# Regrouped per-sample state-update matmuls in PSUM rounds, and full-height operands for the sample-output matmuls of the retention heads

A Trainium2 kernel in Tile, reviewed for correctness before it was run.

## The reference

~~~python
import math
import jax, jax.numpy as jnp
from jax import lax
import numpy as np
D_MODEL = 2048
BATCH = 1
SEQ = 256
DEPTH = 1
DEC_BATCH = 8
DEC_SEQ = 8
PAST_LEN = 2048
PAGE_SIZE = 128
MIX_WIDTH = D_MODEL
RET_HEADS = 4
RET_DK = 256
RET_DV = 256
RET_WIDTH = RET_HEADS * RET_DV
RET_CHUNK = 128
ROPE_BASE = 10000.0
POOL_WINDOWS = (2, 4, 8, 16)
POOL_GROUPS = len(POOL_WINDOWS)
POOL_WIDTH = MIX_WIDTH - RET_WIDTH
POOL_GC = POOL_WIDTH // POOL_GROUPS
POOL_BUF = max(POOL_WINDOWS) - 1
D_FF = int(math.ceil(8 * D_MODEL / 3 / 256) * 256)
IN_WIDTH = 2 * RET_HEADS * RET_DK + 2 * RET_WIDTH + POOL_WIDTH
EPS = 1e-6
kernel_name = "hybrid_retention_pool_decoder_step"
def rms_norm(x, w):
    xf = x.astype(jnp.float32)
    y = xf * lax.rsqrt(jnp.mean(xf * xf, axis=-1, keepdims=True) + EPS)
    return (y * w.astype(jnp.float32)).astype(x.dtype)
def rope(x, pos):
    d = x.shape[-1]
    inv_freq = 1.0 / (ROPE_BASE ** (jnp.arange(0, d, 2, dtype=jnp.float32) / d))
    ang = pos[:, None] * inv_freq[None, :]
    cos = jnp.cos(ang)[None, :, None, :]
    sin = jnp.sin(ang)[None, :, None, :]
    x1, x2 = x[..., : d // 2], x[..., d // 2:]
    return jnp.concatenate([x1 * cos - x2 * sin, x2 * cos + x1 * sin], axis=-1)
def retention_chunk(S, qkv, log_gamma):
    q, k, v = qkv
    C = q.shape[2]
    idx = jnp.arange(C, dtype=jnp.float32)
    diff = idx[:, None] - idx[None, :]
    lg = log_gamma[:, None, None]
    decay = jnp.where(diff[None] >= 0, jnp.exp(jnp.maximum(diff[None], 0.0) * lg), 0.0)
    scores = jnp.einsum('bhid,bhjd->bhij', q, k) * decay[None]
    o_inner = jnp.einsum('bhij,bhje->bhie', scores, v)
    q_dec = jnp.exp((idx[None, :] + 1.0) * log_gamma[:, None])
    o_cross = jnp.einsum('bhid,bhde->bhie', q, S) * q_dec[None, :, :, None]
    k_dec = jnp.exp((C - 1.0 - idx[None, :]) * log_gamma[:, None])
    S_new = jnp.exp(C * log_gamma)[None, :, None, None] * S + jnp.einsum(
        'bhjd,bhje->bhde', k * k_dec[None, :, :, None], v)
    return S_new, o_inner + o_cross
def retention(q, k, v, S0):
    B, H, L, dk = q.shape
    dv = v.shape[-1]
    log_gamma = jnp.log(1.0 - 2.0 ** (-5.0 - jnp.arange(H, dtype=jnp.float32)))
    C = RET_CHUNK if L % RET_CHUNK == 0 else L
    n = L // C
    def to_chunks(t):
        return t.reshape(B, H, n, C, t.shape[-1]).transpose(2, 0, 1, 3, 4)
    S_fin, o = lax.scan(lambda S, c: retention_chunk(S, c, log_gamma), S0,
                        (to_chunks(q), to_chunks(k), to_chunks(v)))
    o = o.transpose(1, 2, 0, 3, 4).reshape(B, H, L, dv)
    return o, S_fin
def multiscale_pool(u, buf, start):
    B, L, _ = u.shape
    xp = jnp.concatenate([buf.astype(jnp.float32), u.astype(jnp.float32)], axis=1)
    cs = jnp.concatenate([jnp.zeros((B, 1, POOL_WIDTH), jnp.float32),
                          jnp.cumsum(xp, axis=1)], axis=1)
    pos = start + jnp.arange(L, dtype=jnp.float32)
    outs = []
    for g, w in enumerate(POOL_WINDOWS):
        sl = slice(g * POOL_GC, (g + 1) * POOL_GC)
        hi = cs[:, POOL_BUF + 1:POOL_BUF + 1 + L, sl]
        lo = cs[:, POOL_BUF + 1 - w:POOL_BUF + 1 - w + L, sl]
        cnt = jnp.minimum(pos + 1.0, float(w))[None, :, None]
        outs.append((hi - lo) / cnt)
    mean = jnp.concatenate(outs, axis=-1)
    pooled = mean - u.astype(jnp.float32)
    new_buf = xp[:, -POOL_BUF:, :]
    return pooled, new_buf
def hybrid_layer(x, S0, pool_buf, start, norm_mix_pre, norm_mix_post, w_in, ret_norm_w,
                 w_pool, pool_scale, w_out, norm_ffn_pre, norm_ffn_post, w_gate, w_up, w_down):
    B, L, _ = x.shape
    pos = start + jnp.arange(L, dtype=jnp.float32)
    h = rms_norm(x, norm_mix_pre)
    proj = h @ w_in
    o1 = RET_HEADS * RET_DK
    o2 = 2 * o1
    o3 = o2 + RET_WIDTH
    o4 = o3 + RET_WIDTH
    q = proj[..., :o1].astype(jnp.float32).reshape(B, L, RET_HEADS, RET_DK)
    k = proj[..., o1:o2].astype(jnp.float32).reshape(B, L, RET_HEADS, RET_DK)
    v = proj[..., o2:o3].astype(jnp.float32).reshape(B, L, RET_HEADS, RET_DV)
    g = proj[..., o3:o4]
    u = proj[..., o4:]
    q = rope(q, pos)
    k = rope(k, pos) * (RET_DK ** -0.5)
    o, S_new = retention(q.transpose(0, 2, 1, 3), k.transpose(0, 2, 1, 3),
                         v.transpose(0, 2, 1, 3), S0.astype(jnp.float32))
    o = o.transpose(0, 2, 1, 3)
    o = o * lax.rsqrt(jnp.mean(o * o, axis=-1, keepdims=True) + EPS)
    o = o * ret_norm_w.astype(jnp.float32).reshape(RET_HEADS, RET_DV)
    ret_out = (jax.nn.silu(g.astype(jnp.float32)) * o.reshape(B, L, RET_WIDTH)).astype(x.dtype)
    pooled, new_buf = multiscale_pool(u, pool_buf, start)
    pooled = pooled.astype(x.dtype).reshape(B, L, POOL_GROUPS, POOL_GC)
    pool_out = jnp.einsum('blgc,gcd->blgd', pooled, w_pool).reshape(B, L, POOL_WIDTH) * pool_scale
    mix = jnp.concatenate([ret_out, pool_out.astype(x.dtype)], axis=-1) @ w_out
    x = x + rms_norm(mix, norm_mix_post)
    hf = rms_norm(x, norm_ffn_pre)
    ff = (jax.nn.silu(hf @ w_gate) * (hf @ w_up)) @ w_down
    x = x + rms_norm(ff, norm_ffn_post)
    return x, S_new, new_buf
def setup_inputs(seed: int = 0) -> dict:
    key = jax.random.key(seed)
    ks = jax.random.split(key, 20)
    f32 = jnp.float32
    def nrm(k, shape, scale):
        return jax.random.normal(k, shape, f32) * scale
    return {
        "x_prompt": nrm(ks[0], (BATCH, SEQ, D_MODEL), 1.0),
        "x_sample": nrm(ks[1], (DEC_BATCH, DEC_SEQ, D_MODEL), 1.0),
        "state_ret": nrm(ks[2], (DEC_BATCH, RET_HEADS, RET_DK, RET_DV), 0.1),
        "state_pool": nrm(ks[3], (DEC_BATCH, POOL_BUF, POOL_WIDTH), 1.0),
        "norm_mix_pre": 1.0 + nrm(ks[4], (D_MODEL,), 0.02),
        "norm_mix_post": 1.0 + nrm(ks[5], (D_MODEL,), 0.02),
        "w_in": nrm(ks[6], (D_MODEL, IN_WIDTH), D_MODEL ** -0.5),
        "ret_norm_w": 1.0 + nrm(ks[7], (RET_WIDTH,), 0.02),
        "w_pool": nrm(ks[8], (POOL_GROUPS, POOL_GC, POOL_GC), POOL_GC ** -0.5),
        "pool_scale": 1.0 + nrm(ks[9], (POOL_WIDTH,), 0.02),
        "w_out": nrm(ks[10], (MIX_WIDTH, D_MODEL), MIX_WIDTH ** -0.5),
        "norm_ffn_pre": 1.0 + nrm(ks[11], (D_MODEL,), 0.02),
        "norm_ffn_post": 1.0 + nrm(ks[12], (D_MODEL,), 0.02),
        "w_gate": nrm(ks[13], (D_MODEL, D_FF), D_MODEL ** -0.5),
        "w_up": nrm(ks[14], (D_MODEL, D_FF), D_MODEL ** -0.5),
        "w_down": nrm(ks[15], (D_FF, D_MODEL), D_FF ** -0.5),
    }
def reference(x_prompt, x_sample, state_ret, state_pool, norm_mix_pre, norm_mix_post, w_in,
              ret_norm_w, w_pool, pool_scale, w_out, norm_ffn_pre, norm_ffn_post,
              w_gate, w_up, w_down):
    weights = (norm_mix_pre, norm_mix_post, w_in, ret_norm_w, w_pool, pool_scale, w_out,
               norm_ffn_pre, norm_ffn_post, w_gate, w_up, w_down)
    yp = x_prompt
    Sp = jnp.zeros((BATCH, RET_HEADS, RET_DK, RET_DV), jnp.float32)
    bp = jnp.zeros((BATCH, POOL_BUF, POOL_WIDTH), x_prompt.dtype)
    for _ in range(DEPTH):
        yp, Sp, bp = hybrid_layer(yp, Sp, bp, 0.0, *weights)
    ys = x_sample
    Ss, bs = state_ret, state_pool
    for _ in range(DEPTH):
        ys, Ss, bs = hybrid_layer(ys, Ss, bs, float(PAST_LEN), *weights)
    new_ret_prompt = Sp.astype(x_prompt.dtype)
    new_pool_prompt = bp.astype(x_prompt.dtype)
    new_ret_sample = Ss.astype(state_ret.dtype)
    new_pool_sample = bs.astype(state_pool.dtype)
    return (yp, ys, new_ret_prompt, new_pool_prompt, new_ret_sample, new_pool_sample)
_drawn_inputs = setup_inputs
def setup_inputs(seed=0):
    import zlib
    import numpy as np
    out = dict(_drawn_inputs(seed))
    spreads = {}
    factors = {'norm_mix_post': 3.322,
     'ret_norm_w': 6.109,
     'pool_scale': 4.177,
     'norm_ffn_pre': 3.485,
     'norm_ffn_post': 5.024}
    for name, (base, spread) in spreads.items():
        noise = np.random.default_rng([zlib.crc32(name.encode()), seed]).standard_normal(out[name].shape)
        drawn = base * np.exp(spread * noise) if base else spread * noise
        out[name] = __import__('jax').numpy.asarray(drawn.astype(out[name].dtype))
    for name, factor in factors.items():
        out[name] = (out[name] * factor).astype(out[name].dtype)
    return out
~~~

## The kernel before

This version passed the check below.

~~~python
from contextlib import ExitStack
import numpy as np
import concourse.bass as bass
import concourse.tile as tile
from concourse import mybir
from concourse.masks import make_identity
from concourse._compat import with_exitstack
F32 = mybir.dt.float32
F32R = mybir.dt.float32r
AF = mybir.ActivationFunctionType
ALU = mybir.AluOpType
PSUM = bass.MemoryType.PSUM
P = 128
D = 2048
KT = D // P
T = 320
TP = 256
TS = 64
NB = 8
NS = 8
H = 4
DK = 256
FF = 5632
EPS = 1e-6
WINDOWS = (2, 4, 8, 16)
PB = 15
SEG = PB + NS
EXT = PB + TP + NB * SEG
N_IN = 10
N_GU = 22
WIDE = 2
PHASES = (6, 5, 6, 5)
AHEAD = (2, 3)
WARM = 11
N_POOL = 2
N_ADDED = 5
RAW = 4
FINE = 2
VEC = {}
_at = 0
for _n, _w in (("mix_pre", 16), ("mix_post", 16), ("ffn_pre", 16), ("ffn_post", 16), ("ret_w", 8), ("pool_s", 8)):
    VEC[_n] = (_at, _w)
    _at += _w
N_VEC = _at
CON = {}
_at = 0
for _n, _w in (("mask_s", 4 * TS), ("kdec", 8), ("kdec_s", 4), ("qdec", 4), ("sel", TS), ("rcnt", 4 * PB)):
    CON[_n] = (_at, _w)
    _at += _w
N_CON = _at
def _constants():
    f32 = np.float32
    inv_freq = f32(1) / (10000.0 ** (np.arange(0, DK, 2, dtype=np.float64) / DK)).astype(f32)
    pos = np.concatenate([np.arange(TP), np.repeat(2048 + np.arange(NS), NB)]).astype(f32)
    ang = (inv_freq[:, None] * pos[None, :]).astype(f32).astype(np.float64)
    trig = np.concatenate([np.cos(ang), np.sin(ang)], axis=1).astype(f32)
    con = np.zeros((P, N_CON), np.float64)
    mask = np.zeros((H, P, P + TP), np.float64)
    lg = np.log(1.0 - 2.0 ** (-5.0 - np.arange(H)))
    ks = DK ** -0.5
    j = np.arange(P)[:, None]
    i = np.arange(TP)[None, :]
    for h in range(H):
        mask[h, :, P:] = np.where(i >= j, np.exp((i - j) * lg[h]), 0.0) * ks
        a = CON["mask_s"][0] + TS * h
        sj = np.arange(TS)[:, None]
        si = np.arange(TS)[None, :]
        ok = (sj % NB == si % NB) & (si >= sj)
        con[:TS, a : a + TS] = np.where(ok, np.exp((si - sj) // NB * lg[h]), 0.0) * ks
        for t in range(2):
            con[:, CON["kdec"][0] + 2 * h + t] = np.exp((TP - 1 - (np.arange(P) + P * t)) * lg[h]) * ks
        con[:TS, CON["kdec_s"][0] + h] = np.exp((NS - 1 - np.arange(TS) // NB) * lg[h]) * ks
        con[:16, CON["qdec"][0] + h] = np.exp((np.arange(16) % NS + 1) * lg[h])
    r = np.arange(P)
    con[r, CON["sel"][0] + r % NS * NB + r // 16] = 1.0
    for g, w in enumerate(WINDOWS):
        a = CON["rcnt"][0] + PB * g
        con[:, a : a + PB] = 1.0 / np.minimum(np.arange(PB) + 1, w)[None, :]
    decay = [float(np.exp(NS * x)) for x in lg]
    return trig, con.astype(f32), mask.astype(f32), decay
@with_exitstack
def layer_kernel(ctx, tc, x, vec, trig, con, mask, pool_in, s_ret, w_in, w_pool, w_out, w_gu, w_dn,
                 y, o_rp, o_pp, o_rs, o_ps, decay):
    nc = tc.nc
    const = ctx.enter_context(tc.tile_pool(name="const", bufs=1))
    slots = ctx.enter_context(tc.tile_pool(name="slots", bufs=1))
    wp = ctx.enter_context(tc.tile_pool(name="wp", bufs=4))
    keep = ctx.enter_context(tc.tile_pool(name="keep", bufs=1))
    dram = ctx.enter_context(tc.tile_pool(name="dram", bufs=4, space=bass.MemoryType.DRAM))
    psm = ctx.enter_context(tc.tile_pool(name="psm", bufs=5, space=PSUM))
    psa = ctx.enter_context(tc.tile_pool(name="psa", bufs=3, space=PSUM))
    vec_t = const.tile([P, N_VEC], F32, name="vec_t")
    nc.gpsimd.dma_start(out=vec_t, in_=vec)
    con_t = const.tile([P, N_CON], F32, name="con_t")
    ones = const.tile([P, P], F32, name="ones")
    nc.vector.memset(ones, 1.0)
    eps_t = const.tile([P, 1], F32, name="eps_t")
    nc.vector.memset(eps_t, EPS)
    ident = const.tile([P, P], F32, name="ident")
    make_identity(nc, ident)
    first = const.tile([P, 1], F32, name="first")
    def col(name, i, p=P):
        a = VEC[name][0] + i
        return vec_t[:p, a : a + 1]
    def cst(name, lo, n, p=P):
        a = CON[name][0] + lo
        return con_t[:p, a : a + n]
    def aux(name):
        return psa.tile([P, 512], F32, tag="aux", name=name)
    def keep_warm(n, name):
        ps = aux(f"warm_{name}")
        for i in range(n):
            nc.tensor.matmul(ps[:, :P], ones, ones, start=True, stop=True)
    def block(dtype, tag, name, width, **kw):
        flat = wp.tile([P, 2 * 512], dtype, tag=tag, name=f"{tag[1:] if tag[0] == 'w' else tag}_{name}", **kw)
        return flat[:, : 2 * width].rearrange("p (k x) -> p k x", k=2)
    def halves(src, name, step=2, between=None):
        hi = block(F32R, "whi", name, src.shape[2])
        lo = block(F32R, "wlo", name, src.shape[2])
        for k in range(0, 2, step):
            ks = slice(k, k + step)
            nc.scalar.copy(hi[:, ks], src[:, ks])
            if between:
                between()
            nc.vector.tensor_tensor(lo[:, ks], src[:, ks], hi[:, ks].bitcast(F32), op=ALU.subtract)
        return hi, lo
    def mm3(ps, w, x_, start, stop):
        (wh, wl), (xh, xl) = w, x_
        nc.tensor.matmul(ps, wh, xh, start=start, stop=False)
        nc.tensor.matmul(ps, wh, xl, start=False, stop=False)
        nc.tensor.matmul(ps, wl, xh, start=False, stop=stop)
    def mm2(ps, w, xh, start):
        nc.tensor.matmul(ps, w[0], xh, start=start, stop=False)
        nc.tensor.matmul(ps, w[1], xh, start=False, stop=False)
    queue, raws, parts = [], {}, {}
    at = dict(load=0, split=0, use=0, ahead=AHEAD[0])
    def next_weights(between=None):
        at["use"] += 1
        prepare(between)
        return parts.pop(at["use"] - 1)
    def prepare(between=None):
        while at["split"] < min(at["use"] + at["ahead"], len(queue)):
            while at["load"] < min(at["split"] + RAW, len(queue)):
                n = at["load"]
                src, name, before, _ = queue[n]
                raws[n] = block(F32, "raw", name, src.shape[2], bufs=RAW)
                step = 1 if n < FINE else 2
                for k in range(0, 2, step):
                    if before:
                        before(k, step)
                    at["last"] = nc.sync.dma_start(out=raws[n][:, k : k + step], in_=src[:, k : k + step])
                at["load"] += 1
            n = at["split"]
            if queue[n][3]:
                queue[n][3]()
            parts[n] = halves(raws.pop(n), queue[n][1], 1 if n < FINE else 2, between)
            at["split"] += 1
    def spread(stages, n):
        done = 0
        for c in range(n):
            while done * (n - 1) < len(stages) * (c + 1) and done < len(stages):
                stages[done]()
                done += 1
            yield
    def project(xh, xl, kts, name, stages=(), feed=None, late=0, blocks=4):
        accs = [psm.tile([P, 512], F32, tag="acc", name=f"acc_{name}_{b}") if b < 5 else aux(f"acc_{name}_{b}")
                for b in range(blocks)]
        n = len(kts) // 2
        steps = spread(stages, n)
        rest = []
        for c in range(n):
            ws = [next_weights(feed and (lambda: feed(c)))]
            if blocks > 4:
                ws.append(next_weights())
            pairs = [(b, k) for b in range(blocks) for k in range(2)]
            if c < late:
                pairs.sort(key=lambda bk: bk[1])
            for i, (b, k) in enumerate(pairs):
                hi, lo = ws[b // 4]
                bs = slice(b % 4 * P, b % 4 * P + P)
                kt = kts[2 * c + k]
                group = dict(start=c == 0 and k == 0, stop=c == n - 1 and k == 1)
                if c >= late:
                    mm3(accs[b][:, :T], (hi[:, k, bs], lo[:, k, bs]), (xh[:, kt, :], xl[:, kt, :]), **group)
                    continue
                mm2(accs[b][:, :T], (hi[:, k, bs], lo[:, k, bs]), xh[:, kt, :], start=group["start"])
                rest.append((accs[b][:, :T], hi[:, k, bs], xl[:, kt, :]))
                if i % blocks == blocks - 1 or i == len(pairs) - 1:
                    while rest:
                        nc.tensor.matmul(*rest.pop(0), start=False, stop=group["stop"])
            next(steps)
        return [a[:, :T] for a in accs]
    def rsqrt(alloc, out, total, width, name):
        y0, a = alloc(f"y0_{name}"), alloc(f"a_{name}")
        nc.scalar.activation(y0, total, AF.Abs_reciprocal_sqrt, scale=1.0 / width)
        nc.vector.tensor_tensor(a, y0, y0, op=ALU.mult)
        nc.vector.scalar_tensor_tensor(a, total, -0.5 / width, a, op0=ALU.mult, op1=ALU.mult)
        nc.vector.scalar_tensor_tensor(out, a, 1.5, y0, op0=ALU.add, op1=ALU.mult)
    def add_eps(out, acc, sq, width):
        nc.vector.scalar_tensor_tensor(out, acc, EPS * width / P, sq, op0=ALU.add, op1=ALU.add)
    late = {}
    def slot(i, dtype, name, n=KT):
        return slots.tile([P, n, T], dtype, tag=f"s{i}", name=name)
    xw_h = slot(0, F32R, "xw_h")
    xw_l = slot(1, F32R, "xw_l")
    mi_h = slot(2, F32R, "mi_h")
    mi_l = slot(3, F32R, "mi_l")
    hf_order = [6, 7, 0, 1, 2, 3, 4, 5]
    hf_kts = [2 * c + k for c in hf_order for k in range(2)]
    order = list(range(2 * H)) + [14, 15, 12, 13, 10, 11, 8, 9]
    with ExitStack() as ret_ctx:
        rp = ret_ctx.enter_context(tc.tile_pool(name="rp", bufs=1))
        def t320(name):
            return rp.tile([P, T], F32, tag="t320", name=name, bufs=4)
        def t640(name):
            return rp.tile([P, 2, T], F32, tag="t640", name=name, bufs=5)
        def s_raw(name):
            return rp.tile([P, 4, DK], F32, tag="s_raw", name=name, bufs=4)
        def ext(flat):
            return flat[:, : 2 * EXT].rearrange("p (a e) -> p a e", a=2)
        ssq = rp.tile([P, 2, 2, T], F32R, tag="cat_q", name="ssq").bitcast(F32)[:, 0]
        xts = {}
        def x_load(c, k, step):
            if k == 0:
                flat = s_raw(f"xt_{c}").rearrange("p a e -> p (a e)")
                xts[c] = flat[:, : 2 * T].rearrange("p (a t) -> p a t", a=2)
            eng = nc.scalar if c < FINE else nc.sync
            ins = eng.dma_start(out=xts[c][:, k : k + step], in_=x[:, 2 * c + k : 2 * c + k + step, :]).ins
            if c == FINE - 1 and k == 2 - step:
                with tc.issue_after(ins):
                    nc.scalar.activation(first, eps_t, AF.Abs_reciprocal_sqrt)
        def x_split(c):
            xt = xts.pop(c)
            for k in range(2):
                kt = 2 * c + k
                if c >= FINE:
                    nc.scalar.mul(xw_h[:, kt, :], xt[:, k, :], col("mix_pre", kt))
                else:
                    nc.vector.tensor_scalar(xw_h[:, kt, :], xt[:, k, :], col("mix_pre", kt), None, op0=ALU.mult)
                nc.vector.scalar_tensor_tensor(xw_l[:, kt, :], xt[:, k, :], col("mix_pre", kt),
                                               xw_h[:, kt, :].bitcast(F32), op0=ALU.mult, op1=ALU.subtract)
            if c == 0:
                nc.scalar.activation(ssq, xt, AF.Square)
            else:
                nc.scalar.activation(xt, xt, AF.Square)
                if c == 1:
                    add_eps(ssq, ssq, xt, D / 2)
                else:
                    nc.vector.tensor_tensor(ssq, ssq, xt, op=ALU.add)
        for g in [*range(2 * H), 2 * H + 1, 2 * H]:
            for c in range(8):
                queue.append((w_in[g, c], f"in{g}_{c}", (lambda k, step, c=c: x_load(c, k, step)) if g == 0 else None,
                              (lambda c=c: x_split(c)) if g == 0 else None))
        def x_again(i):
            if i == 0:
                late["x_t"] = slot(1, F32, "x_t")
            with tc.issue_after(at["last"].ins):
                nc.sync.dma_start(out=late["x_t"][:, 2 * i : 2 * i + 2], in_=x[:, 2 * i : 2 * i + 2])
        for og in range(4):
            for c in range(8):
                i = 8 * og + c - 12
                queue.append((w_out[og, order[2 * c] // 2], f"wo{og}_{c}",
                              (lambda k, step, i=i: x_again(i)) if 0 <= i < KT // 2 else None, None))
        g0 = 0
        for ph, ng in enumerate(PHASES):
            if ph == 0:
                rest = w_gu[WIDE].rearrange("c p (u k) x -> u c p (k x)", u=WIDE)
                for u in range(WIDE):
                    for c in hf_order:
                        queue.append((w_gu[u, c], f"gu{u}_{c}", None, None))
                        queue.append((rest[u, c].rearrange("p (k x) -> p k x", k=2), f"gu{u}_{c}r", None, None))
            g1 = g0 if ph else WIDE + 1
            queue += [(w_gu[g, c], f"gu{g}_{c}", None, None) for g in range(g1, g0 + ng) for c in hf_order]
            queue += [(w_dn[og, g0 + c], f"dn{ph}_{og}_{c}", None, None) for og in range(4) for c in range(ng)]
            g0 += ng
        r_x = rp.tile([P, T], F32, name="r_x")
        p_prompt = rp.tile([P, 8, PB], F32, name="p_prompt")
        cs = rp.tile([P, T], F32, name="cs")
        sn = rp.tile([P, T], F32, name="sn")
        def x_norm():
            tot = aux("tot_x")
            for k in range(2):
                nc.tensor.matmul(tot[:, :T], ones, ssq[:, k], start=k == 0, stop=k == 1)
            trig_t = t640("trig_t")
            with tc.issue_after(at["last"].ins):
                nc.sync.dma_start(out=trig_t, in_=trig)
            rsqrt(t320, r_x, tot[:, :T], D, "x")
            nc.vector.tensor_tensor(cs, trig_t[:, 0, :], r_x, op=ALU.mult)
            nc.vector.tensor_tensor(sn, trig_t[:, 1, :], r_x, op=ALU.mult)
        def rope(pq, pk, name):
            tmp, out = [], []
            for i, (p1, p2) in enumerate((pq, pk)):
                r = t640(f"{name}_r{i}")
                a1, a2 = t320(f"{name}_a{i}"), t320(f"{name}_b{i}")
                nc.vector.tensor_tensor(r[:, 0], p1, cs, op=ALU.mult)
                nc.vector.tensor_tensor(a1, p1, sn, op=ALU.mult)
                nc.vector.tensor_tensor(a2, p2, sn, op=ALU.mult)
                nc.vector.tensor_tensor(r[:, 1], p2, cs, op=ALU.mult)
                tmp.append((r, a1, a2))
            for i, (r, a1, a2) in enumerate(tmp):
                nc.vector.tensor_tensor(r[:, 0], r[:, 0], a2, op=ALU.subtract)
                nc.vector.tensor_tensor(r[:, 1], r[:, 1], a1, op=ALU.add)
                cat = rp.tile([P, 2, 2, T], F32R, tag=f"cat_{'qk'[i]}", name=f"{name}_cat{i}")
                nc.scalar.copy(cat[:, :, 0, :], r)
                nc.vector.tensor_tensor(cat[:, :, 1, :], r, cat[:, :, 0, :].bitcast(F32), op=ALU.subtract)
                out.append((r, cat))
            return out
        s_raws, kept_state = {}, {}
        def s_load(n):
            if n < 4 * H:
                s_raws[n] = s_raw(f"s_raw{n}")
                nc.gpsimd.dma_start(out=s_raws[n], in_=s_ret[n // 4, n % 4])
        def split2(hi, lo, src):
            nc.scalar.copy(hi, src)
            nc.vector.tensor_tensor(lo, src, hi.bitcast(F32), op=ALU.subtract)
        def split2_scaled(hi, lo, src, scale):
            nc.scalar.mul(hi, src, scale)
            nc.vector.scalar_tensor_tensor(lo, src, scale, hi.bitcast(F32), op0=ALU.mult, op1=ALU.subtract)
        def cross(h, bp, q_s, x_d):
            raw = s_raws[4 * h + bp]
            hi, lo = halves(raw.rearrange("p (k x) e -> p k (x e)", k=2), f"s{h}_{bp}")
            ps = aux(f"cr{h}_{bp}")
            for b in range(2):
                for t in range(2):
                    for n_, s_ in enumerate((lo, hi)):
                        nc.tensor.matmul(ps[:16, b * DK : b * DK + DK],
                                         q_s[:, t, 2 * bp + b].rearrange("p s j -> p (s j)"),
                                         s_[:, b, t * DK : t * DK + DK],
                                         start=t == 0 and n_ == 0, stop=t == 1 and n_ == 1)
            cr = rp.tile([16, 2, DK], F32, tag="cr", name=f"cr_sb{h}_{bp}")
            nc.scalar.mul(cr, ps[:16].rearrange("p (b e) -> p b e", b=2), cst("qdec", h, 1, 16))
            nc.gpsimd.dma_start(out=x_d[2 * bp : 2 * bp + 2].rearrange("b r e -> r b e"), in_=cr)
        def head(h, accs_qk, project_vg):
            (q_r, q_c), (k_r, k_c) = rope(accs_qk[:2], accs_qk[2:], f"qk{h}")
            msk = rp.tile([P, 384], F32, tag="msk", name=f"msk{h}")
            if h:
                nc.gpsimd.dma_start(out=msk, in_=mask[h])
            else:
                with tc.issue_after(at["last"].ins):
                    nc.sync.dma_start(out=msk, in_=mask[h])
            x_d = dram.tile([NB, 16, DK], F32, tag="x_d", name=f"x_d{h}")
            kv_d = dram.tile([4, NS, NB, 2, DK], F32R, tag="kv_d", name=f"kv_d{h}")
            smp = rp.tile([TS, 2, 2, DK], F32R, tag="smp", name=f"smp{h}")
            ktok = keep.tile([P, 2, 2, DK], F32R, tag="ktok", name=f"ktok{h}")
            q_s = rp.tile([P, 2, NB, 2, NS], F32R, tag="q_s", name=f"q_s{h}")
            sd = rp.tile([P, 2, TP], F32, tag="st", name=f"sd{h}")
            sd_h = rp.tile([P, 2, TP], F32R, tag="sd_h", name=f"sd_h{h}")
            sd_l = rp.tile([P, 2, TP], F32R, tag="sd_l", name=f"sd_l{h}")
            sds = rp.tile([TS, TS], F32, tag="sds", name=f"sds{h}")
            def k_tokens():
                ps = aux(f"tpk{h}")
                for t in range(2):
                    for e in range(2):
                        nc.tensor.transpose(ps[:, t * DK + e * P : t * DK + e * P + P],
                                            k_r[:, e, t * P : t * P + P], ident)
                for t in range(2):
                    split2_scaled(ktok[:, 0, t], ktok[:, 1, t], ps[:, t * DK : t * DK + DK], cst("kdec", 2 * h + t, 1))
            def scores():
                ps = aux(f"sc{h}")
                for jt in range(2):
                    js = slice(jt * P, jt * P + P)
                    for t in range(2):
                        mm3(ps[:, jt * TP : jt * TP + TP], (k_c[:, t, 0, js], k_c[:, t, 1, js]),
                            (q_c[:, t, 0, :TP], q_c[:, t, 1, :TP]), start=t == 0, stop=t == 1)
                for jt in range(2):
                    nc.vector.tensor_tensor(sd[:, jt], ps[:, jt * TP : jt * TP + TP],
                                            msk[:, P * (1 - jt) : P * (1 - jt) + TP], op=ALU.mult)
                split2(sd_h, sd_l, sd)
            def k_sample():
                ps = aux(f"tps{h}")
                for e in range(2):
                    nc.tensor.transpose(ps[:TS, e * P : e * P + P], k_r[:, e, TP:T], ident)
                split2_scaled(smp[:, 1, 0], smp[:, 1, 1], ps[:TS, :DK], cst("kdec_s", h, 1, TS))
                for t in range(2):
                    qt = q_r[:, t, TP:].rearrange("p (j b) -> p b j", b=NB)
                    split2(q_s[:, t, :, 0], q_s[:, t, :, 1], qt)
            def sample_scores():
                ps = aux(f"scs{h}")
                for t in range(2):
                    mm3(ps[:TS, :TS], (k_c[:, t, 0, TP:T], k_c[:, t, 1, TP:T]),
                        (q_c[:, t, 0, TP:T], q_c[:, t, 1, TP:T]), start=t == 0, stop=t == 1)
                nc.vector.tensor_tensor(sds, ps[:TS, :TS], cst("mask_s", TS * h, TS, TS), op=ALU.mult)
            if h == 0:
                s_load(2)
                s_load(3)
            accs = project_vg([k_sample, k_tokens, scores, sample_scores] +
                              [lambda bp=bp: cross(h, bp, q_s, x_d) for bp in range(3)])
            v_t = t640(f"v_t{h}")
            g_t = t640(f"g_t{h}")
            for e in range(2):
                nc.vector.tensor_tensor(v_t[:, e, :], accs[e], r_x, op=ALU.mult)
            for e in range(2):
                nc.vector.tensor_tensor(g_t[:, e, :], accs[2 + e], r_x, op=ALU.mult)
            nc.scalar.activation(g_t, g_t, AF.Silu)
            vtok = keep.tile([P, 2, 2, DK], F32R, tag="vtok", name=f"vtok{h}")
            vs_f = rp.tile([TS, DK], F32, tag="vs_f", name=f"vs_f{h}")
            o_t = t640(f"o_t{h}")
            kv = rp.tile([P, 2, 2, DK], F32R, tag="kv", name=f"kv{h}")
            def v_sample():
                ps = aux(f"tvs{h}")
                for e in range(2):
                    nc.tensor.transpose(ps[:TS, e * P : e * P + P], v_t[:, e, TP:T], ident)
                nc.vector.tensor_copy(vs_f, ps[:TS, :DK])
                split2(smp[:, 0, 0], smp[:, 0, 1], ps[:TS, :DK])
                for q in range(4):
                    both = smp.rearrange("p a s e -> p (a s) e")[:, q % 2 : 3 + q // 2 : 2 + q // 2 - q % 2]
                    nc.gpsimd.dma_start(out=kv_d[q].rearrange("j b a e -> (j b) a e"), in_=both)
                for bp in range(4):
                    kv_load(bp)
            def kv_load(bp):
                nc.gpsimd.dma_start(out=kv[32 * bp : 32 * bp + 32],
                                    in_=kv_d.rearrange("q j b a e -> (q j) b a e")[:, 2 * bp : 2 * bp + 2])
            def v_tokens():
                ps = aux(f"tpv{h}")
                for t in range(2):
                    for e in range(2):
                        nc.tensor.transpose(ps[:, t * DK + e * P : t * DK + e * P + P],
                                            v_t[:, e, t * P : t * P + P], ident)
                split2(vtok[:, 0], vtok[:, 1], ps.rearrange("p (t e) -> p t e", t=2))
            def outputs():
                po = aux(f"o{h}")
                for e in range(2):
                    es = slice(e * P, e * P + P)
                    for jt in range(2):
                        mm3(po[:, e * TP : e * TP + TP], (vtok[:, 0, jt, es], vtok[:, 1, jt, es]),
                            (sd_h[:, jt], sd_l[:, jt]), start=jt == 0, stop=jt == 1)
                nc.scalar.copy(o_t[:, :, :TP], po.rearrange("p (e t) -> p e t", e=2))
            def new_state(bp):
                raw, ks = s_raws.pop(4 * h + bp), slice(32 * bp, 32 * bp + 32)
                for b in range(2):
                    ps = aux(f"ns{h}_{bp}_{b}")
                    for t in range(2):
                        nc.tensor.matmul(ps[:, t * DK : t * DK + DK], kv[ks, b, 1, t * P : t * P + P], kv[ks, b, 0, :],
                                         start=True, stop=True)
                    sl = raw[:, 2 * b : 2 * b + 2, :]
                    nc.vector.scalar_tensor_tensor(sl, sl, decay[h], ps.rearrange("p (t e) -> p t e", t=2),
                                                   op0=ALU.mult, op1=ALU.add)
                nc.gpsimd.dma_start(out=o_rs[h, bp], in_=raw)
                s_load(4 * h + bp + 4)
            def sample_outputs():
                cx = rp.tile([P, DK], F32, tag="cx", name=f"cx{h}")
                nc.gpsimd.dma_start(out=cx, in_=x_d.rearrange("b r e -> (b r) e"))
                ps = aux(f"os{h}")
                for e in range(2):
                    es = slice(e * P, e * P + P)
                    nc.tensor.matmul(ps[:, e * TS : e * TS + TS], vs_f[:, es], sds, start=True, stop=False)
                    nc.tensor.matmul(ps[:, e * TS : e * TS + TS], cx[:, es], cst("sel", 0, TS), start=False, stop=True)
                nc.scalar.copy(o_t[:, :, TP:], ps[:, : 2 * TS].rearrange("p (e t) -> p e t", e=2))
            def gate():
                sq = t640(f"osq{h}")
                nc.scalar.activation(sq, o_t, AF.Square)
                ps = aux(f"on{h}")
                add_eps(sq[:, 0], sq[:, 0], sq[:, 1], DK)
                nc.tensor.matmul(ps[:, :T], ones, sq[:, 0], start=True, stop=True)
                r_o = t320(f"r_o{h}")
                rsqrt(t320, r_o, ps[:, :T], DK, f"o{h}")
                for e in range(2):
                    nc.vector.scalar_tensor_tensor(o_t[:, e], o_t[:, e], col("ret_w", 2 * h + e), r_o,
                                                   op0=ALU.mult, op1=ALU.mult)
                nc.vector.tensor_tensor(o_t, o_t, g_t, op=ALU.mult)
                split2(mi_h[:, 2 * h : 2 * h + 2], mi_l[:, 2 * h : 2 * h + 2], o_t)
            if h == H - 1:
                kept_state.update(ktok=ktok, vtok=vtok)
            state = [lambda: final_state(h, ktok, vtok, rp)()] if h < H - 1 else []
            return [v_sample, v_tokens, outputs] + state + [lambda: cross(h, 3, q_s, x_d)] + [
                lambda bp=bp: new_state(bp) for bp in range(4)] + [sample_outputs, gate]
        def final_state(h, ktok, vtok, pool):
            ps = aux(f"st{h}")
            for e in range(2):
                es = slice(e * P, e * P + P)
                for t in range(2):
                    mm3(ps[:, e * DK : e * DK + DK], (ktok[:, 0, t, es], ktok[:, 1, t, es]),
                        (vtok[:, 0, t], vtok[:, 1, t]), start=t == 0, stop=t == 1)
            def store():
                st = pool.tile([P, 2, DK], F32, tag="st", name=f"st_sb{h}")
                nc.scalar.copy(st, ps.rearrange("p (t e) -> p t e", t=2))
                nc.gpsimd.dma_start(out=o_rp[h].rearrange("(t p) e -> p t e", p=P), in_=st)
            return store
        def pool_group(gp, accs):
            stages = []
            for g_ in (1, 0):
                g = 2 * gp + g_
                ue = ext(s_raw(f"ue{g}").rearrange("p a e -> p (a e)"))
                us = ue[:, :, PB + TP :].rearrange("p e (b s) -> p e b s", s=SEG)
                nc.gpsimd.memset(ue[:, :, :PB], 0.0)
                for e in range(2):
                    nc.scalar.copy(us[:, e, :, :PB], p_state[g][:, e])
                    nc.vector.tensor_tensor(ue[:, e, PB : PB + TP], accs[2 * g_ + e][:, :TP], r_x[:, :TP], op=ALU.mult)
                    nc.vector.tensor_tensor(us[:, e, :, PB:], accs[2 * g_ + e][:, TP:].rearrange("p (j b) -> p b j", b=NB),
                                            r_x[:, TP:].rearrange("p (j b) -> p b j", b=NB), op=ALU.mult)
                stages += pool_stages(g, ue, us)
            return stages
        def pool_stages(g, ue, us):
            w = WINDOWS[g]
            st = {}
            def windows():
                gs = slice(2 * g, 2 * g + 2)
                nc.scalar.copy(p_prompt[:, gs], ue[:, :, TP : PB + TP])
                for e in range(2):
                    nc.scalar.copy(p_state[g][:, e], us[:, e, :, NS:])
                nc.gpsimd.dma_start(out=o_pp[:, gs], in_=p_prompt[:, gs])
                nc.gpsimd.dma_start(out=o_ps[:, gs], in_=p_state[g])
                raw = rp.tile([P, 2, TP], F32, tag="st", name=f"wp{g}").rearrange("p a e -> p (a e)")
                nc.gpsimd.dma_start(out=raw, in_=w_pool[g])
                cur, step, lo_ = ue, 1, 0
                while step < w:
                    shape, tag = ([P, 2, 2, T], "cat_k") if step in (1, 4) else ([P, 2, 2, DK], "kv")
                    flat = rp.tile(shape, F32R, tag=tag, name=f"uw{g}_{step}").bitcast(F32)
                    nx = ext(flat.rearrange("p a s e -> p (a s e)"))
                    lo_ += step
                    nc.vector.tensor_tensor(nx[:, :, lo_:], cur[:, :, lo_:], cur[:, :, lo_ - step : EXT - step], op=ALU.add)
                    cur, step = nx, 2 * step
                st.update(cur=cur, raw=raw)
            def means():
                cur = st["cur"]
                pl = t640(f"pl{g}")
                nc.vector.scalar_tensor_tensor(pl[:, :, :TP], cur[:, :, PB : PB + TP], 1.0 / w, ue[:, :, PB : PB + TP],
                                               op0=ALU.mult, op1=ALU.subtract)
                for e in range(2):
                    fix = rp.tile([P, PB], F32, tag="fix", name=f"fix{g}_{e}", bufs=2)
                    nc.vector.tensor_tensor(fix, cur[:, e, PB : 2 * PB], cst("rcnt", PB * g, PB), op=ALU.mult)
                    nc.vector.tensor_tensor(pl[:, e, :PB], fix, ue[:, e, PB : 2 * PB], op=ALU.subtract)
                    nc.vector.scalar_tensor_tensor(
                        pl[:, e, TP:].rearrange("p (j b) -> p b j", b=NB),
                        cur[:, e, PB + TP :].rearrange("p (b s) -> p b s", s=SEG)[:, :, PB:], 1.0 / w,
                        us[:, e, :, PB:], op0=ALU.mult, op1=ALU.subtract)
                pc = rp.tile([P, 2, 2, T], F32R, tag="cat_q", name=f"pc{g}")
                split2(pc[:, 0], pc[:, 1], pl)
                wh = rp.tile([P, 2, TP], F32R, tag="sd_h", name=f"wph{g}").rearrange("p a e -> p (a e)")
                wl = rp.tile([P, 2, TP], F32R, tag="sd_l", name=f"wpl{g}").rearrange("p a e -> p (a e)")
                split2(wh, wl, st["raw"])
                st.update(pc=pc, wh=wh, wl=wl)
            def mapped():
                pc, wh, wl = st["pc"], st["wh"], st["wl"]
                for e in range(2):
                    ps = aux(f"pp{g}_{e}")
                    for t in range(2):
                        ws = slice(t * DK + e * P, t * DK + e * P + P)
                        mm3(ps[:, :T], (wh[:, ws], wl[:, ws]), (pc[:, 0, t], pc[:, 1, t]), start=t == 0, stop=t == 1)
                    kt = 2 * H + 2 * g + e
                    split2_scaled(mi_h[:, kt], mi_l[:, kt], ps[:, :T], col("pool_s", 2 * g + e))
            return [windows, means, mapped]
        def idle():
            pass
        def tables():
            with tc.issue_after(at["last"].ins):
                nc.sync.dma_start(out=con_t, in_=con)
        p_state = {}
        def pool_states(gp):
            flat = [rp.tile([P, 384], F32, tag="msk", name=f"ps{2 * gp + 1}"),
                    rp.tile([P, 2, NB, 2, NS], F32R, tag="q_s", name=f"ps{2 * gp}").bitcast(F32)
                    .rearrange("p t b s j -> p (t b s j)")]
            for g_, f in zip((1, 0), flat):
                g = 2 * gp + g_
                p_state[g] = f[:, : 2 * NB * PB].rearrange("p (e b s) -> p e b s", e=2, b=NB)
                nc.gpsimd.dma_start(out=p_state[g], in_=pool_in[:, 2 * g : 2 * g + 2])
        keep_warm(8, "first")
        stages = [idle, idle, tables, lambda: s_load(0), lambda: s_load(1), x_norm]
        for h in range(H):
            accs = project(xw_h, xw_l, range(KT), f"qk{h}", stages, late=0 if h else FINE)
            if h == 0:
                kept = [t640(f"qk_raw{i}") for i in range(2)]
                kept = [t_[:, e] for t_ in kept for e in range(2)]
                for t_, acc in zip(kept, accs):
                    nc.scalar.copy(t_, acc)
                accs = kept
            stages = head(h, accs, lambda st: project(xw_h, xw_l, range(KT), f"vg{h}", st))
        for gp in (1, 0):
            accs = project(xw_h, xw_l, range(KT), f"u{gp}", stages + [lambda: pool_states(gp)])
            stages = pool_group(gp, accs)
        at["ahead"] = AHEAD[1]
        accs = project(mi_h, mi_l, order, "wo0", stages + [idle])
    fp = ctx.enter_context(tc.tile_pool(name="fp", bufs=1))
    def f320(name):
        return fp.tile([P, T], F32, tag="t320", name=name, bufs=6)
    mix = slot(0, F32, "mix")
    x_t = late["x_t"]
    def add_square(acc, src, i, name):
        if i == 0:
            nc.scalar.activation(acc, src, AF.Square)
            return None
        sq = f320(name)
        nc.scalar.activation(sq, src, AF.Square)
        if i >= KT - 2:
            return sq
        if i == 1:
            return add_eps(acc, acc, sq, D)
        nc.vector.tensor_tensor(acc, acc, sq, op=ALU.add)
    def norm(acc, last, r, name, fill=None):
        tot_ = aux(f"tot_{name}")
        parts_ = [acc, *last]
        for i, part in enumerate(parts_):
            nc.tensor.matmul(tot_[:, :T], ones, part, start=i == 0, stop=i == len(parts_) - 1)
        if fill:
            fill()
        rsqrt(f320, r, tot_[:, :T], D, name)
    hf_h = slot(2, F32R, "hf_h")
    hf_l = slot(3, F32R, "hf_l")
    r_m = fp.tile([P, T], F32, name="r_m")
    r_f = fp.tile([P, T], F32, name="r_f")
    r_y = fp.tile([P, T], F32, name="r_y")
    ss_m = fp.tile([P, T], F32, name="ss_m")
    ss_x = fp.tile([P, T], F32, name="ss_x")
    ss_y = fp.tile([P, T], F32, name="ss_y")
    for og in range(3):
        if og:
            accs = project(mi_h, mi_l, order, f"wo{og}")
        for b in range(4):
            m = 4 * og + b
            add_square(ss_m, accs[b], m, f"msq{m}")
            nc.scalar.mul(mix[:, m], accs[b], col("mix_post", m))
    with tc.manual_schedule(engines={mybir.EngineType.PE, mybir.EngineType.DVE, mybir.EngineType.Activation}):
        at["ahead"] -= 1
        accs = project(mi_h, mi_l, order, "wo3")
        sqs = [add_square(ss_m, accs[b], 12 + b, f"msq{12 + b}") for b in range(4)]
        at["ahead"] += 1
        def hf_add(c, eng=nc.vector):
            ms = slice(2 * c, 2 * c + 2)
            t_ = fp.tile([P, 2, T], F32, tag="mt", name=f"mt{c}", bufs=2)
            eng.tensor_tensor(t_, mix[:, ms], r_m.unsqueeze(1).to_broadcast([P, 2, T]), op=ALU.mult)
            eng.tensor_tensor(x_t[:, ms], x_t[:, ms], t_, op=ALU.add)
            for m in (2 * c, 2 * c + 1):
                nc.scalar.mul(hf_h[:, m], x_t[:, m], col("ffn_pre", m))
        def hf_sub(m):
            nc.vector.scalar_tensor_tensor(hf_l[:, m], x_t[:, m], col("ffn_pre", m), hf_h[:, m].bitcast(F32),
                                           op0=ALU.mult, op1=ALU.subtract)
        def hf_square(m):
            sq = ss_x if m == 0 else f320(f"xsq{m}")
            nc.scalar.activation(sq, x_t[:, m], AF.Square)
            if m == 1:
                nc.gpsimd.tensor_scalar(sq, sq, EPS * D / P, None, op0=ALU.add)
            if m:
                nc.gpsimd.tensor_tensor(ss_x, ss_x, sq, op=ALU.add)
        def scaled(m):
            t_ = f320(f"mt_{m}")
            nc.vector.scalar_tensor_tensor(t_, accs[m - 12], col("mix_post", m), r_m, op0=ALU.mult, op1=ALU.mult)
            return t_
        def fill():
            stores.append(final_state(H - 1, kept_state["ktok"], kept_state["vtok"], fp))
            keep_warm(WARM, "m")
        stores = []
        def hf_first():
            norm(ss_m, sqs[2:], r_m, "m", fill)
            t_ = scaled(12)
            for m in range(12, 16):
                nc.vector.tensor_tensor(x_t[:, m], x_t[:, m], t_, op=ALU.add)
                nc.scalar.mul(hf_h[:, m], x_t[:, m], col("ffn_pre", m))
                if m < 15:
                    t_ = scaled(m + 1)
                hf_sub(m)
            for c in range(N_POOL):
                hf_add(c, nc.gpsimd)
        prepare(hf_first)
        stores[0]()
        def feed(c):
            if N_POOL - 1 < c + 1 < 6:
                hf_add(hf_order[c + 3])
            if c + 2 < 8:
                for k in range(2):
                    hf_sub(2 * hf_order[c + 2] + k)
        def hf_stage(c):
            for k in range(2):
                hf_square(2 * hf_order[c + 2] + k)
            if c < 2:
                for k in range(2):
                    hf_square(12 + 2 * c + k)
        stages = [lambda c=c: hf_stage(c) for c in range(6)] + [lambda: norm(ss_x, [], r_f, "f")]
        first_gu = project(hf_h, hf_l, hf_kts, "gu0", stages, feed, late=2, blocks=6)
    nc.gpsimd.dma_start(out=y[:, :N_ADDED], in_=x_t[:, :N_ADDED])
    nf = 2 * max(PHASES)
    a_h = slot(0, F32R, "a_h", nf)
    a_l = fp.tile([P, nf, T], F32R, name="a_l")
    ff = fp.tile([P, KT, T], F32, name="ff")
    g0 = 0
    for ph, ng in enumerate(PHASES):
        units = [3] * WIDE + [2] * (ng - WIDE - 1) if ph == 0 else [2] * ng
        f0 = 0
        for gi, w in enumerate(units):
            name = f"{ph}_{gi}"
            accs = project(hf_h, hf_l, hf_kts, f"gu{name}", blocks=2 * w) if ph or gi else first_gu
            gs, us = [f320(f"ga{name}_{e}") for e in range(w)], [f320(f"up{name}_{e}") for e in range(w)]
            for t_, acc in zip(gs + us, accs):
                nc.vector.tensor_tensor(t_, acc, r_f, op=ALU.mult)
            for e in range(w):
                f = f0 + e
                nc.scalar.activation(gs[e], gs[e], AF.Silu)
                nc.vector.tensor_tensor(us[e], us[e], gs[e], op=ALU.mult)
                split2(a_h[:, f], a_l[:, f], us[e])
            f0 += w
        last = ph == len(PHASES) - 1
        for og in range(4):
            accs = project(a_h, a_l, range(2 * ng), f"dn{ph}_{og}")
            for b in range(4):
                m = 4 * og + b
                if ph == 0:
                    nc.scalar.copy(ff[:, m], accs[b])
                else:
                    nc.vector.tensor_tensor(ff[:, m], ff[:, m], accs[b], op=ALU.add)
                if last:
                    sqs.append(add_square(ss_y, ff[:, m], m, f"ysq{m}"))
                    nc.scalar.mul(ff[:, m], ff[:, m], col("ffn_post", m))
                    if m == 1:
                        nc.scalar.activation(first, ss_y[:, :1], AF.Abs_reciprocal_sqrt)
        g0 += ng
    norm(ss_y, sqs[-2:], r_y, "y")
    at_ = 0
    for n, added in ((1, True), (2, True), (2, True), (3, False), (3, False), (3, False), (2, False)):
        ms = slice(at_, at_ + n)
        r_n = r_y.unsqueeze(1).to_broadcast([P, n, T])
        if added:
            nc.vector.tensor_tensor(x_t[:, ms], ff[:, ms], r_n, op=ALU.mult)
            nc.gpsimd.dma_start(out=y[:, ms], in_=x_t[:, ms], accum_op=ALU.add)
        else:
            nc.vector.tensor_tensor(ff[:, ms], ff[:, ms], r_n, op=ALU.mult)
            nc.vector.tensor_tensor(x_t[:, ms], x_t[:, ms], ff[:, ms], op=ALU.add)
            nc.sync.dma_start(out=y[:, ms], in_=x_t[:, ms])
        at_ += n
def _pairs(w, n=512):
    return w.reshape(-1, 2, P, n).transpose(0, 2, 1, 3)
def kernel(**inputs):
    import concourse.bacc as _bacc
    import concourse.tile as _tile
    from concourse.bass_utils import run_bass_kernel_spmd as _run
    a = {k: np.asarray(v) for k, v in inputs.items()}
    trig, con, mask, decay = _constants()
    tok = np.concatenate([a["x_prompt"].reshape(TP, D), a["x_sample"].transpose(1, 0, 2).reshape(TS, D)], axis=0)
    x = tok.T.reshape(KT, P, T).transpose(1, 0, 2)
    names = ("norm_mix_pre", "norm_mix_post", "norm_ffn_pre", "norm_ffn_post", "ret_norm_w", "pool_scale")
    vec = np.concatenate([a[n].reshape(-1, P).T for n in names], axis=1)
    wi = a["w_in"]
    groups = []
    for h in range(H):
        c = [wi[:, o + h * DK : o + (h + 1) * DK] for o in (0, 1024, 2048, 3072)]
        groups += [np.concatenate(c[:2], axis=1), np.concatenate(c[2:], axis=1)]
    groups += [wi[:, 4096:4608], wi[:, 4608:]]
    w_in = np.stack([_pairs(g) for g in groups])
    w_out = np.stack([_pairs(a["w_out"][:, 512 * g : 512 * g + 512]) for g in range(4)])
    wide = [_pairs(np.concatenate([a[n][:, 3 * P * u : 3 * P * u + 3 * P] for n in ("w_gate", "w_up")], axis=1), 6 * P)
            for u in range(WIDE)]
    w_gu = np.stack([w[..., :512] for w in wide] + [
        np.stack([w[..., 512:] for w in wide], axis=2).reshape(8, P, 2, 512)] + [
        _pairs(np.concatenate([a["w_gate"][:, DK * g : DK * g + DK], a["w_up"][:, DK * g : DK * g + DK]], axis=1))
        for g in range(WIDE + 1, N_GU)
    ])
    w_dn = np.stack([_pairs(a["w_down"][:, 512 * g : 512 * g + 512]) for g in range(4)])
    w_pool = a["w_pool"].reshape(2, 2, 2, P, DK).transpose(0, 1, 3, 2, 4).reshape(4, P, 512)
    s_ret = a["state_ret"].reshape(4, 2, H, 2, P, DK).transpose(2, 0, 4, 1, 3, 5).reshape(H, 4, P, 4, DK)
    pool_in = a["state_pool"].reshape(NB, PB, 8, P).transpose(3, 2, 0, 1)
    ins = dict(x=x, vec=vec, trig=trig.reshape(P, 2, T), con=con, mask=mask, pool_in=pool_in, s_ret=s_ret,
               w_in=w_in, w_pool=w_pool, w_out=w_out, w_gu=w_gu, w_dn=w_dn)
    outs = dict(y=(P, KT, T), rp=(H, DK, DK), pp=(P, 8, PB), rs=(H, 4, P, 4, DK), ps=(P, 8, NB, PB))
    nc = _bacc.Bacc("TRN2", target_bir_lowering=False, num_devices=1)
    arrays, args = {}, []
    for name, v in ins.items():
        v = np.ascontiguousarray(v)
        arrays[f"in_{name}"] = v
        args.append(nc.dram_tensor(f"in_{name}", v.shape, mybir.dt.from_np(v.dtype), kind="ExternalInput").ap())
    for name, shape in outs.items():
        args.append(nc.dram_tensor(f"out_{name}", shape, F32, kind="ExternalOutput").ap())
    with _tile.TileContext(nc, schedule_with_timeline_sim=True) as tc:
        layer_kernel(tc, *args, decay)
    r = _run(nc, [arrays], core_ids=[0])
    got = {n: r.results[0][f"out_{n}"] for n in outs}
    yt = got["y"].transpose(2, 1, 0).reshape(T, D)
    y_p = np.ascontiguousarray(yt[:TP]).reshape(1, TP, D)
    y_s = np.ascontiguousarray(yt[TP:].reshape(NS, NB, D).transpose(1, 0, 2))
    rp = got["rp"].reshape(1, H, DK, DK)
    pp = np.ascontiguousarray(got["pp"].transpose(2, 1, 0)).reshape(1, PB, 1024)
    rs = got["rs"].reshape(H, 4, P, 2, 2, DK).transpose(1, 3, 0, 4, 2, 5)
    rs = np.ascontiguousarray(rs).reshape(NB, H, DK, DK)
    ps = np.ascontiguousarray(got["ps"].transpose(2, 3, 1, 0)).reshape(NB, PB, 1024)
    return y_p, y_s, rp, pp, rs, ps
~~~

## The change

The state update for the decode samples runs as three rounds of K=32 matmuls. Each round starts once the previous round's last evictions are done, so that products on different row groups and different PSUM banks can issue back to back. `sample_outputs` moves ahead of the rounds, and its second operand pair is padded with zeros to 128 partitions so that both accumulating matmuls use the whole array. `vs_f` and `sds` become permanent tiles that are cleared once, and each head overwrites only their first 64 rows.

~~~diff
--- before.py
+++ after.py
@@ -47,8 +47,9 @@
 for _n, _w in (("mask_s", 4 * TS), ("kdec", 8), ("kdec_s", 4), ("qdec", 4), ("sel", TS), ("rcnt", 4 * PB)):
     CON[_n] = (_at, _w)
     _at += _w
 N_CON = _at
+SYNC = mybir.DependencyInfo(mybir.DependencyClass.Sync, mybir.DependencyReason.DATA)
 def _constants():
     f32 = np.float32
     inv_freq = f32(1) / (10000.0 ** (np.arange(0, DK, 2, dtype=np.float64) / DK)).astype(f32)
     pos = np.concatenate([np.arange(TP), np.repeat(2048 + np.arange(NS), NB)]).astype(f32)
@@ -88,8 +89,12 @@
     keep = ctx.enter_context(tc.tile_pool(name="keep", bufs=1))
     dram = ctx.enter_context(tc.tile_pool(name="dram", bufs=4, space=bass.MemoryType.DRAM))
     psm = ctx.enter_context(tc.tile_pool(name="psm", bufs=5, space=PSUM))
     psa = ctx.enter_context(tc.tile_pool(name="psa", bufs=3, space=PSUM))
+    vs_f = keep.tile([P, DK], F32, name="vs_f")
+    nc.vector.memset(vs_f, 0.0)
+    sds = keep.tile([P, TS], F32, name="sds")
+    nc.vector.memset(sds, 0.0)
     vec_t = const.tile([P, N_VEC], F32, name="vec_t")
     nc.gpsimd.dma_start(out=vec_t, in_=vec)
     con_t = const.tile([P, N_CON], F32, name="con_t")
     ones = const.tile([P, P], F32, name="ones")
@@ -345,9 +350,8 @@
             q_s = rp.tile([P, 2, NB, 2, NS], F32R, tag="q_s", name=f"q_s{h}")
             sd = rp.tile([P, 2, TP], F32, tag="st", name=f"sd{h}")
             sd_h = rp.tile([P, 2, TP], F32R, tag="sd_h", name=f"sd_h{h}")
             sd_l = rp.tile([P, 2, TP], F32R, tag="sd_l", name=f"sd_l{h}")
-            sds = rp.tile([TS, TS], F32, tag="sds", name=f"sds{h}")
             def k_tokens():
                 ps = aux(f"tpk{h}")
                 for t in range(2):
                     for e in range(2):
@@ -378,9 +382,9 @@
                 ps = aux(f"scs{h}")
                 for t in range(2):
                     mm3(ps[:TS, :TS], (k_c[:, t, 0, TP:T], k_c[:, t, 1, TP:T]),
                         (q_c[:, t, 0, TP:T], q_c[:, t, 1, TP:T]), start=t == 0, stop=t == 1)
-                nc.vector.tensor_tensor(sds, ps[:TS, :TS], cst("mask_s", TS * h, TS, TS), op=ALU.mult)
+                nc.vector.tensor_tensor(sds[:TS], ps[:TS, :TS], cst("mask_s", TS * h, TS, TS), op=ALU.mult)
             if h == 0:
                 s_load(2)
                 s_load(3)
             accs = project_vg([k_sample, k_tokens, scores, sample_scores] +
@@ -392,16 +396,15 @@
             for e in range(2):
                 nc.vector.tensor_tensor(g_t[:, e, :], accs[2 + e], r_x, op=ALU.mult)
             nc.scalar.activation(g_t, g_t, AF.Silu)
             vtok = keep.tile([P, 2, 2, DK], F32R, tag="vtok", name=f"vtok{h}")
-            vs_f = rp.tile([TS, DK], F32, tag="vs_f", name=f"vs_f{h}")
             o_t = t640(f"o_t{h}")
             kv = rp.tile([P, 2, 2, DK], F32R, tag="kv", name=f"kv{h}")
             def v_sample():
                 ps = aux(f"tvs{h}")
                 for e in range(2):
                     nc.tensor.transpose(ps[:TS, e * P : e * P + P], v_t[:, e, TP:T], ident)
-                nc.vector.tensor_copy(vs_f, ps[:TS, :DK])
+                nc.vector.tensor_copy(vs_f[:TS], ps[:TS, :DK])
                 split2(smp[:, 0, 0], smp[:, 0, 1], ps[:TS, :DK])
                 for q in range(4):
                     both = smp.rearrange("p a s e -> p (a s) e")[:, q % 2 : 3 + q // 2 : 2 + q // 2 - q % 2]
                     nc.gpsimd.dma_start(out=kv_d[q].rearrange("j b a e -> (j b) a e"), in_=both)
@@ -424,29 +427,43 @@
                     for jt in range(2):
                         mm3(po[:, e * TP : e * TP + TP], (vtok[:, 0, jt, es], vtok[:, 1, jt, es]),
                             (sd_h[:, jt], sd_l[:, jt]), start=jt == 0, stop=jt == 1)
                 nc.scalar.copy(o_t[:, :, :TP], po.rearrange("p (e t) -> p e t", e=2))
-            def new_state(bp):
-                raw, ks = s_raws.pop(4 * h + bp), slice(32 * bp, 32 * bp + 32)
-                for b in range(2):
-                    ps = aux(f"ns{h}_{bp}_{b}")
+            evicted = []
+            def new_states(some):
+                pss = [aux(f"ns{h}_{bp}_{b}") for bp, b in some]
+                def product(i, t):
+                    (bp, b), ps = some[i], pss[i]
+                    ks = slice(32 * bp, 32 * bp + 32)
+                    return nc.tensor.matmul(ps[:, t * DK : t * DK + DK], kv[ks, b, 1, t * P : t * P + P],
+                                            kv[ks, b, 0, :], start=True, stop=True).ins
+                i0 = 0 if evicted else len(some) - 1
+                start = product(i0, 0)
+                for e in evicted[-2:]:
+                    tc.add_manual_dep(start, e.name, SYNC, reason="a round at a time")
+                with tc.issue_after(start):
                     for t in range(2):
-                        nc.tensor.matmul(ps[:, t * DK : t * DK + DK], kv[ks, b, 1, t * P : t * P + P], kv[ks, b, 0, :],
-                                         start=True, stop=True)
+                        for i in range(len(some)):
+                            if t or i != i0:
+                                product(i, t)
+                for (bp, b), ps in zip(some, pss):
+                    raw = s_raws[4 * h + bp]
                     sl = raw[:, 2 * b : 2 * b + 2, :]
-                    nc.vector.scalar_tensor_tensor(sl, sl, decay[h], ps.rearrange("p (t e) -> p t e", t=2),
-                                                   op0=ALU.mult, op1=ALU.add)
-                nc.gpsimd.dma_start(out=o_rs[h, bp], in_=raw)
-                s_load(4 * h + bp + 4)
+                    evicted.append(nc.vector.scalar_tensor_tensor(
+                        sl, sl, decay[h], ps.rearrange("p (t e) -> p t e", t=2), op0=ALU.mult, op1=ALU.add).ins)
+                    if b:
+                        nc.gpsimd.dma_start(out=o_rs[h, bp], in_=s_raws.pop(4 * h + bp))
+                        s_load(4 * h + bp + 4)
+            rounds = [[(bp, 0) for bp in range(3)], [(bp, 1) for bp in range(3)], [(3, 0), (3, 1)]]
             def sample_outputs():
                 cx = rp.tile([P, DK], F32, tag="cx", name=f"cx{h}")
                 nc.gpsimd.dma_start(out=cx, in_=x_d.rearrange("b r e -> (b r) e"))
                 ps = aux(f"os{h}")
                 for e in range(2):
                     es = slice(e * P, e * P + P)
-                    nc.tensor.matmul(ps[:, e * TS : e * TS + TS], vs_f[:, es], sds, start=True, stop=False)
-                    nc.tensor.matmul(ps[:, e * TS : e * TS + TS], cx[:, es], cst("sel", 0, TS), start=False, stop=True)
-                nc.scalar.copy(o_t[:, :, TP:], ps[:, : 2 * TS].rearrange("p (e t) -> p e t", e=2))
+                    nc.tensor.matmul(ps[:, e * TS : e * TS + TS], cx[:, es], cst("sel", 0, TS), start=True, stop=False)
+                    nc.tensor.matmul(ps[:, e * TS : e * TS + TS], vs_f[:, es], sds, start=False, stop=True)
+                evicted.append(nc.scalar.copy(o_t[:, :, TP:], ps[:, : 2 * TS].rearrange("p (e t) -> p e t", e=2)).ins)
             def gate():
                 sq = t640(f"osq{h}")
                 nc.scalar.activation(sq, o_t, AF.Square)
                 ps = aux(f"on{h}")
@@ -461,10 +478,11 @@
                 split2(mi_h[:, 2 * h : 2 * h + 2], mi_l[:, 2 * h : 2 * h + 2], o_t)
             if h == H - 1:
                 kept_state.update(ktok=ktok, vtok=vtok)
             state = [lambda: final_state(h, ktok, vtok, rp)()] if h < H - 1 else []
-            return [v_sample, v_tokens, outputs] + state + [lambda: cross(h, 3, q_s, x_d)] + [
-                lambda bp=bp: new_state(bp) for bp in range(4)] + [sample_outputs, gate]
+            return [v_sample, v_tokens, outputs] + state + [
+                lambda: cross(h, 3, q_s, x_d), sample_outputs, lambda: new_states(rounds[0]),
+                gate, lambda: new_states(rounds[1]), lambda: new_states(rounds[2])]
         def final_state(h, ktok, vtok, pool):
             ps = aux(f"st{h}")
             for e in range(2):
                 es = slice(e * P, e * P + P)
~~~

## The check

The check is the build for the chip, then a run in the instruction-level simulator with its race detector on. The run must end, and the outputs must be finite and agree with the reference within bounds. The ways it can end:

A. it passes
B. a data race: two accesses to the same memory (SBUF, PSUM or DRAM) that nothing orders, a PSUM bank conflict among them
C. a semaphore race: a wait that different increments can meet, or an increment or clear that is not ordered with a wait and can change what the wait sees
D. deadlock or hang: instructions wait on each other for ever, whether the build finds the cycle, the simulator stops, or the run times out
E. NaN or inf turns up in an output or on the way
F. wrong values: finite, but they differ from the reference by more than the check allows
G. a read of memory that was never written or still holds another tile's data, or an access out of bounds
H. the build refuses the kernel: no space, an operand or instruction that the hardware rules do not allow, or a check of the builder such as low-precision accumulation
I. the chip stops the program with an error

## The review, before the run

**PSUM slots, tag `aux`, three banks.** After `cross(h, 3)` a head first writes these tiles in order: `os`, three tiles of round 0, `on`, three of round 1, two of round 2.
- `evicted` belongs to the head. `sample_outputs` appends its copy before `new_states(rounds[0])` runs, so `i0` is always 0. First writes therefore follow the `aux` calls: 0, 1, 2.
- Round 0 needs the banks of `cr` and `os`. Their readers are ACT operations that need nothing from the round.
- `on` takes a bank from a round 0 eviction.
- The third tile of round 1 may wait for `on`, which is released by the `rsqrt` reads. Those reads do not depend on round 1.
- No cycle was found.

**Manual edges.** `tc.add_manual_dep(start, e.name, SYNC, ...)` makes `start` wait on `e`. This is the direction `issue_after` describes, where later instructions hold an edge to the earlier one.
- Round 0 waits on the `os` copy. Rounds 1 and 2 wait on the last two DVE evictions of the round before.
- All targets are traced earlier and none depends on `start`.
- `issue_after(start)` only adds PE edges towards an earlier PE instruction.
- Bank reuse does not rest on these edges, because each slot's own release still orders it.

**Row groups and banks.** In rounds 0 and 1, `bp` = 0, 1, 2 use rows 0, 32 and 64, each with its own bank. Both `t` products of one bank share a row group. Round 2 uses rows 96–127 for two banks, so those products run in order. No two row groups write one bank in the same round. Each product has `start=True, stop=True` on its own 256 columns. The second start clears written-bits, not data, as in the earlier version.

**Sample outputs.** For each `e`, the `cx` matmul has `start=True` and the `vs_f` matmul closes the group. The `e=0` group is complete before the `e=1` start clears the bank's bits. `cx` has all 128 rows from `x_d`.

**Uninitialised rows.** `vs_f` and `sds` are now `[P, ...]`, and the matmul reads rows 64–127. `nc.vector.memset(vs_f, 0.0)` and `nc.vector.memset(sds, 0.0)` cover them. Later writes touch only `[:TS]`, so the padding stays zero and adds exact zeros.

**Reuse over heads.** `sds` is written in `sample_scores` and `vs_f` in `v_sample`. Both are read in `sample_outputs` before the next head's writes in program order. Tile orders the write after the read on the persistent tile.

**State buffers.** Round 0 updates half `b=0` of states 0–2. Round 1 updates `b=1`, then pops, stores and calls `s_load`. Round 2 does both halves of state 3 and pops at `b=1`.
- Each store follows both halves.
- `cross(h, 3)` reads state 3 before round 2 overwrites it.
- Every load for head h+1 is traced before its crosses.

**Stages.** The list is 10 long for h < 3 and 9 for the last head, plus `pool_states`. With n = 8, `spread` finishes them all. `kv`, `q_s` and `msk` still have their last readers before the pool stages take those tags.

**SBUF space.** `keep` grows by 1024 + 256 bytes per partition and `rp` shrinks by the same. The retention phase stays near 212,512 bytes, of about 208 KiB (the Trainium skill's SBUF page). The FFN phase comes to about 201,900. It fits.

**Numerics.** The products are the same; only the order of two fp32 accumulations changes.

**Least trust.** The `new_states` rounds deserve the least trust: a new `SYNC` dependency class, plus a round that fills all three `aux` banks. If something fails, it is a build-time slot cycle or a refusal of the manual edge. The dependencies traced above show neither.

Chances: A 87%, B 3%, C 1%, D 4%, E 0.5%, F 1.5%, G 1%, H 1.5%, I 0.5%.

Forecast: A.

## The result

The version passed the check. It also gave the right result on a Trainium2 chip.

## Why

The result, a pass plus a right result on a Trainium2 chip, shows that the version meets its check. No run with a part left out is shown, so the reasons below come from reading the code, and each slip named is not run.

**Zero padding.** `vs_f` and `sds` grew to 128 rows, and the matmul `vs_f[:, es], sds` contracts over all of them. Each head writes only `vs_f[:TS]` and `sds[:TS]`. Rows 64 to 127 are defined by `nc.vector.memset(vs_f, 0.0)` and `nc.vector.memset(sds, 0.0)`, and nothing writes them later. Both clears are needed. With one missing, the matmul would read rows 64 to 127 of that tile, which were never written.

**One copy over four heads.** The tiles are no longer allocated afresh per head. `sample_outputs` of one head is traced as a stage of the next head's qk projection. The next `sample_scores` and `v_sample` come later, so Tile orders the overwrite after the read. Had `sample_outputs` been delayed past the next `sample_scores`, it would have used the next head's scores.

**PSUM slots.** `aux` has three banks. From `cross(h, 3)` on, the first writes run `cr`, `os`, three of round 0, `on`, three of round 1, two of round 2.
- Round 0 takes the banks of `cr`, `os` and the tile before them, `st` for h < 3 or `o` for the last head. All three are emptied by ACT operations that need nothing from the round.
- `on` comes after round 0 and takes a bank that a round 0 eviction gives back.
- A round 1 tile may wait for `on`, whose readers in `rsqrt` do not need round 1.

Three tiles per round is the most that the tag holds at once. In a four-tile round the fourth tile's first product would have had to wait for an eviction of the same round, so the products could not all issue back to back.

**Manual edges.** The edges go from `start` to earlier evictions. `sample_outputs` appends its copy first, so `i0` is 0 in every round and the tiles are first written in the order of their `aux` calls. The opposite direction would have made the last two round 0 evictions wait for the round 1 start, the reverse of the stated pacing. By the slot order that start could still take the bank that `on` gives back, so the finished build does not by itself prove the direction; that rests on reading the call. Bank reuse itself rests on the tile releases, not on these edges.

**Row groups.** In rounds 0 and 1, `ks` selects the 32-row groups that start at rows 0, 32 and 64, and each group writes its own bank. Round 2 uses rows 96 to 127 for both banks. The skill's PSUM page says two writes at the same time from different row tiles of one tiling mode into one bank and quadrant raise a collision. Giving two `bp` values one bank in a round would have invited that.

**State halves.** `b=0` of states 0 to 2 is updated in round 0 and `b=1` in round 1. The `if b:` guard keeps the store, the `pop` and `s_load` until both halves are done. Without it, round 0 would pop the state and round 1 would not find it.

**Accumulation order.** The `cx` product now has `start=True` and the `vs_f` product `stop=True`. Each `e` finishes before the next start clears the bank's bits. Moving each matmul together with its old flags would have dropped the `cx` term, because the later `start=True` would overwrite it.

The evidence does not show whether the rounds or the `SYNC` edges make the kernel faster, nor whether the edges are needed.

## On a chip

A simulator pass leaves open how the products on different row groups overlap in silicon, where writes from two row tiles into one bank and quadrant can end in an error or in silently wrong sums. That rests on chip measurements in the skill's PSUM page. The reported chip run gave the right result, which settles it for that run, while the timing gain is not shown.

## The review in hindsight

The forecast of A was right. Two steps decided it: counting the first writes of `aux` ("`os`, three tiles of round 0, `on`, three of round 1, two of round 2") and reading which way the manual edge points.

There is one small gap in the slot step. "Round 0 needs the banks of `cr` and `os`" names two holders for three banks. The third is `st` for h < 3 or `o` for the last head. `nc.scalar.copy` in `store` or in `outputs` empties it, so the conclusion stands, but that holder was not written out.

The padding and the accumulation flags were each closed by a quoted line or flag.

## What to carry to other kernels

When matmuls are regrouped into rounds, list the first writes of the PSUM tag in code order against its slot count, and name the reader that empties each bank a round needs. Check that matmuls on different row groups in one round write different banks. When an operand is padded to 128 partitions, find the clear of the padding on both operands and confirm that no later write touches it. For a hand-added dependency, establish which instruction waits, and whether the slot releases alone already order the reuse.
